# A change to a kernel

A Trainium2 kernel in raw Bass. Each change is traced through the code before it is run; then its result is given, and at the end why.

## The inputs

From the reference program:

~~~python
D_MODEL = 1024
BATCH = 1
SEQ = 512
DEPTH = 1
GDN_HEADS = 8
GDN_DK = 128
GDN_DV = 128
SSD_HEADS = 16
SSD_HEADDIM = 64
SSD_GROUPS = 2
SSD_STATE = 128
CONV_K = 4
CHUNK = 64
D_FF = 2816
FFN_CONV_K = 3
EPS = 1e-6
GDN_QK = GDN_HEADS * GDN_DK
GDN_V = GDN_HEADS * GDN_DV
SSD_D = SSD_HEADS * SSD_HEADDIM
SSD_BC = SSD_GROUPS * SSD_STATE
SSD_HPG = SSD_HEADS // SSD_GROUPS
MIX_WIDTH = GDN_V + SSD_D
GDN_CONV_CH = 2 * GDN_QK + GDN_V
SSD_CONV_CH = SSD_D + 2 * SSD_BC
IN_SPLITS = (GDN_QK, GDN_QK, GDN_V, GDN_V, GDN_HEADS, GDN_HEADS,
             SSD_D, SSD_D, SSD_BC, SSD_BC, SSD_HEADS)
D_IN_PROJ = sum(IN_SPLITS)
GRID_W = 64
CTX_LEN = 256
N_FOURIER_GROUPS = 4
FOURIER_GROUP_DIM = 128
FOURIER_WIDTH = N_FOURIER_GROUPS * FOURIER_GROUP_DIM
NA_HEADS = 8
HEAD_DIM = 64
NA_WIDTH = NA_HEADS * HEAD_DIM
IN_WIDTH = FOURIER_WIDTH + 3 * NA_WIDTH
WIN_ROWS = 8
WIN_COLS = 16
N_BRANCHES = 2
D_FF_2 = 4 * D_MODEL
ROPE_THETA = 10000.0
NORM_EPS = 1e-6
N_MOD = 6
def setup_inputs(seed=0):
    out = dict(first_inputs(seed))
    for name, value in second_inputs(seed + 1).items():
        if name != "x":
            out[name + "_2"] = value
    return out
def setup_inputs(seed=0):
    import zlib
    import numpy as np
    out = dict(_drawn_inputs(seed))
    spreads = {}
    factors = {'ssd_conv_b': 2.96,
     'ffn_conv_b': 3.436,
     'ctx_2': 4.15,
     'norm1_g_2': 8.0,
     'norm2_g_2': 12.384,
     'q_norm_g_2': 8.0,
     'k_norm_g_2': 8.0,
     'rpb_2': 8.0}
    for name, (base, spread) in spreads.items():
        noise = np.random.default_rng([zlib.crc32(name.encode()), seed]).standard_normal(out[name].shape)
        drawn = base * np.exp(spread * noise) if base else spread * noise
        out[name] = __import__('jax').numpy.asarray(drawn.astype(out[name].dtype))
    for name, factor in factors.items():
        out[name] = (out[name] * factor).astype(out[name].dtype)
    return out
~~~

## The kernel

This version passes the check below. Parts that the changes do not touch are left out, as marked.

~~~python
from contextlib import ExitStack
import concourse.bass as bass
import numpy as np
from concourse import mybir
F32 = mybir.dt.float32
F32R = mybir.dt.float32r
ACT = mybir.ActivationFunctionType
ALU = mybir.AluOpType
AX = mybir.AxisListType
ds = bass.ds
P = 128
T = 512
# ... lines 13 to 18 left out
CH = 36
Q0, K0, X0, V0, B0, C0 = 0, 8, 16, 24, 32, 34
# ... lines 21 to 30 left out
ORDER = [*range(X0, V0), *range(B0, CH), *range(K0, X0), *range(Q0, K0), *range(V0, B0)]
# ... lines 32 to 76 left out
    both = np.concatenate([np.cos(ang), -np.sin(ang[:, 1:T // 2])], 1) * scale
# ... lines 78 to 85 left out
FT_ = 0
# ... lines 87 to 151 left out
def program(nc, a, laid, cst, dft, gmod, gcum, gpad, gexp, moved, out):
    ctx = ExitStack()
    with ctx:
        def sb(name, shape, dt=F32):
            return ctx.enter_context(nc.sbuf_tensor(name, shape, dt))
        S = {}
        def sem(name):
            if name not in S:
                S[name] = ctx.enter_context(nc.semaphore(name))
            return S[name]
        WH = sb("w_high", [P, 2, 1024], F32R)
        WL = sb("w_low", [P, 2, 1024], F32R)
        with nc.sbuf_tensor("early", [P, 4096], F32) as E:
# ... lines 165 to 185 left out
        PS = ctx.enter_context(nc.psum_tensor("acc", [P, 8, 512], F32))
# ... lines 187 to 206 left out
        IDN, UPR, ONE, NOT = (C1[:, k * P:(k + 1) * P] for k in range(4))
        FT = arena(FT_, CH, T)
# ... lines 209 to 329 left out
        BC = E[:, 2 * T:3 * T]
# ... lines 331 to 349 left out
        DG = arena(B0 * T, 32, 32)
# ... lines 351 to 357 left out
        def z_gate(i):
            return arena(ZA_ + i * T, T) if i < 4 else FT[:, B0 + i - 4, :]
        def y_square_of(i):
            return FT[:, C0 + (i % 4 > 0), :]
        def y_rstd(g):
            return FT[:, B0 + g, :]
# ... lines 364 to 366 left out
        def each(v, n):
            return v.unsqueeze(1).to_broadcast([P, n, v.shape[1]])
# ... lines 369 to 511 left out
        def _(pe):
# ... lines 513 to 563 left out
                    for f in range(2):
                        m = tile_products(0, f, i)
                m.then_inc(sem("rows_done"), 1)
                for t in range(1, NT):
                    for f in range(2):
                        for i in range(4):
                            m = tile_products(t, f, i)
                        if f == 0 and t > 1:
                            between(t, m)
                    if t < NT - 1:
                        m.then_inc(sem("rows_done"), 1)
                m.then_inc(sem("w_used"), 4)
            def down(n0, a0, n, between, freed=None, order=range(NT)):
                row_block(0, n0, 0, a0, True, freed, tiles=order, used_by=order[-1])
                for j in range(1, 4):
                    row_block(0, n0 + j, j, a0, False)
                whole = (n - 4) // 4
                if whole > 2:
                    with pe.Fori(1, whole) as g:
                        for j in range(4):
                            row_block(g, n0 + j, j, a0, False)
                else:
                    for j in range(4, 4 * whole):
                        row_block(0, n0 + j, j, a0, False)
                for j in range(4 * whole, n - 4):
                    row_block(0, n0 + j, j, a0, False)
                last_rows(n0, a0, n, between)
            def turn_tile(x, bank):
                for k in range(KD):
                    m = pe.transpose(PS[:, bank + k // 4, (k % 4) * P:(k % 4 + 1) * P], x[:, k * P:(k + 1) * P], IDN)
                m.then_inc(sem("n_turned"), 1)
            pe.wait_ge(sem("consts_in"), 32)
            for t in range(NT):
                pe.wait_ge(sem("n_x"), t + 1)
                for k in range(KD - 1):
                    m = pe.transpose(PS[:, FIRST[k], t * P:(t + 1) * P], XN[:, t, k * P:(k + 1) * P], IDN)
                    if t == NT - 1:
                        m.then_inc(sem("n_turned"), 1)
            pe.wait_ge(sem("n_low"), 1)
            for t in range(NT):
                m = pe.transpose(PS[:, FIRST[KD - 1], t * P:(t + 1) * P], XN[:, t, (KD - 1) * P:KD * P], IDN)
            m.then_inc(sem("n_turned"), 1)
            def conv(n):
                if n > 17:
                    pe.wait_ge(sem("conv_step"), 3 * n + 3)
                elif n > 3:
                    pe.wait_ge(sem("conv_step"), 3 * n - 3)
                column_block(0, CONV_N + n, conv_bank(n), HH, HL, first=0 if n == 0 else None)
            for n in range(4):
                conv(n)
            pe.wait_ge(sem("params_in"), 96)
            for k in range(0, KD, 4):
                for n, h in enumerate((HH, HL)):
                    for g in range(4):
                        m = pe.matmul(PS[32 * g:32 * g + 32, 7, :], small_w[:, k + g, :], h[:, k + g, :].bitcast(F32),
                                      start=k + n == 0, stop=k + n == KD - 3)
            m.then_inc(sem("narrow"), 1)
            conv(4)
            pe.wait_ge(sem("narrow"), 2)
            for t in range(NT):
                m = pe.matmul(PS[:, 7, t * 32:(t + 1) * 32], narrow[:, t * P:(t + 1) * P], fourfold,
                              start=True, stop=True)
            m.then_inc(sem("proj_done"), 1)
            for n in range(5, 12):
                conv(n)
            pe.wait_ge(sem("logdec_ready"), 1)
            for c in range(NT):
                pe.matmul(PS[0:24, 6, c * P:(c + 1) * P], logdec[:, c, :], UPR, start=True, stop=True)
            pe.matmul(PS[:, 4, 0:96], UPR, logdec.rearrange("p a b -> p (a b)"), start=True, stop=True)
            pe.matmul(PS[:, 5, 0:96], ONE, logdec.rearrange("p a b -> p (a b)"), start=True, stop=True)\
                .then_inc(sem("cum_done"), 1)
            def state_turn(c):
                tc = slice(c * P, (c + 1) * P)
                if c:
                    pe.wait_ge(sem("s_state"), 2 * c)
                else:
                    pe.wait_ge(sem("conv_out"), SS_N)
                    pe.wait_ge(sem("cum_exp"), 3)
                for i in range(8):
                    pe.transpose(PS[:, 2 + i // 4, (i % 4) * P:(i % 4 + 1) * P], FT[:, X0 + i, tc], IDN)
# ... lines 644 to 650 stand in the diff
                tc = slice(c * P, (c + 1) * P)
                if c:
                    pe.wait_ge(sem("s_y"), 2 * c)
                pe.wait_ge(sem("s_x"), c + 1)
                pe.wait_ge(sem("s_m_even"), c + 1)
                pe.wait_ge(sem("s_m_odd"), c + 1)
                for g in range(2):
                    for i in range(4):
                        for e in range(2):
                            h = 2 * i + e
                            m = pe.matmul(PS[64 * e:64 * e + 64, 3 + 2 * g, i * P:(i + 1) * P],
                                          arena(TT_ + (8 * g + h) * PD, PD), weights(c, g)[:, h * P:(h + 1) * P],
                                          start=True, stop=True)
                for g in range(2 if c else 0):
                    for i in range(4):
                        m = pe.matmul(PS[:, 6 + g, i * P:(i + 1) * P], arena(SS_ + g * 512 + i * P, P),
                                      FT[:, C0 + g, tc], start=True, stop=True)
                if c < NT - 1:
                    pe.wait_ge(sem("s_x_late"), c + 1)
                for g in range(2 if c < NT - 1 else 0):
                    m = pe.matmul(PS[:, 2 + 2 * g, :], BC[:, g * P:(g + 1) * P], arena(NM_ + g * 512, 512),
                                  start=True, stop=True)
                m.then_inc(sem("s_sum"), 1)
            for c in range(NT):
                n = QK_N + 4 * c
                conv(n)
                state_turn(c)
                conv(n + 1)
                conv(n + 2)
                conv(n + 3)
                state_out(c)
            def sums(a):
                pe.wait_ge(sem("qk_square"), 4 * a + 4)
                for g in range(4):
                    m = pe.matmul(PS[32 * g:32 * g + 32, [2, 3, 4, 7][a], :], ONE[:, 0:32],
                                  squares_of(4 * a + g), start=True, stop=True)
                m.then_inc(sem("qk_sum"), 1)
            def sums_turn(a):
                pe.wait_ge(sem("qk_sum_out"), a + 1)
                for c in range(NT):
                    m = pe.transpose(PS[:, [5, 6, 2, 3][a], c * P:(c + 1) * P], sums_of(a)[:, c * P:(c + 1) * P], IDN)
                m.then_inc(sem("qk_turn"), 1)
            def gram(u):
                c, q = divmod(u, 2)
                tc = slice(c * P, (c + 1) * P)
                b = 2 + 2 * (u % 3)
                if u > 2:
                    pe.wait_ge(sem("d_gram_out"), u - 2)
                else:
                    pe.wait_ge(sem("qk_eps"), 2)
                for h in range(4):
                    pe.matmul(PS[:, b, h * P:(h + 1) * P], FT[:, K0 + 4 * q + h, tc],
                              FT[:, K0 + 4 * q + h, tc], start=True, stop=True)
                for h in range(4):
                    m = pe.matmul(PS[:, b + 1, h * P:(h + 1) * P], FT[:, K0 + 4 * q + h, tc],
                                  FT[:, Q0 + 4 * q + h, tc], start=True, stop=True)
                m.then_inc(sem("d_gram"), 1)
            def gated(i, halves=(0, 1), ks=None):
                if i < 2:
                    pe.wait_ge(sem("conv_step"), 3 * (CH + i) + 3)
                else:
                    pe.wait_ge(sem("z_silu"), i - 1)
                split_ready(0, Z_N + i)
                for k in range(4 * halves[0], 4 * halves[-1] + 4) if ks is None else ks:
                    c = slice(k * P, (k + 1) * P)
                    m = products(PS[:, i % 2, :], WH[:, (Z_N + i) % 2, c], WL[:, (Z_N + i) % 2, c],
                                 HH[:, k, :], HL[:, k, :], k == 0, k == KD - 1)
                if k == KD - 1:
                    m.then_inc(sem("w_used"), 1)
            def y_sums(g, i, last):
                pe.wait_ge(sem("y_square"), i + 1)
                if i % 4 == 0:
                    pe.wait_ge(sem("y_added"), [3, 5][g])
                m = pe.matmul(PS[:, 6 + g, :], ONE, y_square_of(i), start=i % 4 == 0, stop=last)
                if last:
                    m.then_inc(sem("y_sum"), 1)
            def merge_in_32():
                pe.wait_ge(sem("d_blocks"), 1)
                for n in range(32):
                    at = PSF[:, 1024 + 32 * n:1024 + 32 * n + 32]
# ... lines 731 to 760 left out
            def turn_kv(c, q):
# ... lines 762 to 770 left out
                if c < NT - 1:
                    for h in range(4):
                        pe.transpose(PS[:, b, h * P:(h + 1) * P], FT[:, K0 + 4 * q + h, tc], IDN)
                for h in range(4):
                    m = pe.transpose(PS[:, b + 1, h * P:(h + 1) * P], FT[:, V0 + 4 * q + h, tc], IDN)
                m.then_inc(sem("d_turned"), 1)
            def k_state(c, q):
                tc = slice(c * P, (c + 1) * P)
                pe.wait_ge(sem("d_state"), 2 * c - 1 + q)
                for h in range(4 * q, 4 * q + 4):
                    m = pe.matmul(PS[:, 4 + 3 * q, (h % 4) * P:(h % 4 + 1) * P], FT[:, K0 + h, tc], SD[:, h, :],
                                  start=True, stop=True)
                m.then_inc(sem("d_ks"), 1)
            def q_state(c, q):
                tc = slice(c * P, (c + 1) * P)
                pe.wait_ge(sem("d_vs"), 2 * c + q + 1)
                for h in range(4 * q, 4 * q + 4):
                    m = pe.matmul(PS[:, 3 + 3 * q, (h % 4) * P:(h % 4 + 1) * P], FT[:, Q0 + h, tc], SD[:, h, :],
# ... lines 789 to 1167 left out
        def _(act):
# ... lines 1169 to 1205 left out
                    kc = slice(k * P, (k + 1) * P)
                    m = f(XN[:, t, kc], PS[:, 2 * t, kc], ACT.Identity, scale=MODC[:, row, k:k + 1],
                          bias=MODC[:, row + 1, k:k + 1])
                m.then_inc(sem("n_even"), 1)
            def high_of(t, count):
                act.wait_ge(sem("n_even"), count)
                act.wait_ge(sem("n_odd"), count)
                f(HH[:, :, t * P:(t + 1) * P], XN[:, t, :].rearrange("p (k t) -> p k t", t=P), ACT.Copy)\
                    .then_inc(sem("n_high"), 1)
            def down(n0, a0, n, src, ready):
                for m in range(2, n):
                    ready(m)
                    act_split(0, m, a0, n0, src)
                    if m < n - 4:
                        split(0, n0 + m)
                    else:
                        split_last(n0 + m, m - (n - 4))
                if n0 + n < END_N:
                    for i in range(2):
                        split_next(n0 + n, i)
            act.preload_act_table_set("silu_and_others")
            norm(0, NT)
            split(0, 0)
            split(0, 1)
            act.wait_ge(sem("consts_in"), 32)
            first_high(lambda k: PAR[:, 1, 60 + k:61 + k])
            act.wait_ge(sem("params_in"), 96)
            f(cond[:, :, 0], PAR[:, 4, 64:72], ACT.Silu).then_inc(sem("cond"), 1)
            f(cond[:, :, 1], PAR[:, 4, 72:80], ACT.Silu).then_inc(sem("cond"), 1)
            def conv_in(n):
                split(0, CONV_N + n + 2)
                used(0, CONV_N + n)
                if n > 1:
                    act.wait_ge(sem("conv_out"), n - 1)
                f(tap(n), PS[:, conv_bank(n), :], ACT.Copy, scale=CW[:, 3 * CH + TAPS[n]:3 * CH + TAPS[n] + 1])\
                    .then_inc(sem("tap"), 1)
            def conv_post(n):
                act.wait_ge(sem("conv_step"), 6 + 3 * n + 3)
                f(FT[:, ORDER[n], :], tap(n), ACT.Silu, bias=CW[:, 4 * CH + TAPS[n]:4 * CH + TAPS[n] + 1])\
                    .then_inc(sem("conv_out"), 1)
            def conv(n):
                conv_in(n)
                if n:
                    conv_post(n - 1)
            for n in range(4):
                conv(n)
            act.wait_ge(sem("narrow"), 1)
            f(narrow, PS[:, 7, :], ACT.Copy).then_inc(sem("narrow"), 1)
            for n in range(4, 6):
                conv(n)
            act.preload_act_table_set("exp_and_others")
            act.wait_ge(sem("softplus"), 1)
            f(sp_e, sp_e, ACT.Exp, scale=-1.0).then_inc(sem("softplus"), 1)
            f(nega, head_log, ACT.Exp).then_inc(sem("softplus"), 1)
            f(beta, proj[:, :, 0:8], ACT.Exp, scale=-1.0).then_inc(sem("softplus"), 1)
            act.preload_act_table_set("silu_and_others")
            for n in range(6, 12):
                conv(n)
            act.wait_ge(sem("cum_done"), 1)
            f(cum_rows, PS[0:24, 6, :], ACT.Copy).then_inc(sem("cum_out"), 1)
            act.preload_act_table_set("exp_and_others")
            act.wait_ge(sem("cum_out"), 2)
            act.dma_start(gcum, cum_rows).then_inc(sem("rows_stored"), 16)
            f(ecum, ncum, ACT.Exp, scale=-1.0).then_inc(sem("cum_exp"), 1)
            f(edec, edec, ACT.Exp).then_inc(sem("cum_exp"), 1)
            f(etot, PS[:, 5, 0:96].rearrange("p (a b) -> p a b", b=24), ACT.Exp).then_inc(sem("cum_exp"), 1)
            act.preload_act_table_set("silu_and_others")
            conv_post(11)
            def state_exp(c):
                act.preload_act_table_set("exp_and_others")
                for g in range(2):
                    act.wait_ge(sem("s_diff"), 2 * c + g + 1)
                    f(weights(c, g), weights(c, g), ACT.Exp).then_inc(sem("s_exp"), 1)
                if c:
                    act.wait_ge(sem(f"s_fade_in{c % 2}"), 32 if c < 3 else 64)
                    f(arena(ER_[c % 2], 1024), arena(ER_[c % 2], 1024), ACT.Exp).then_inc(sem("s_fade"), 1)
                act.preload_act_table_set("silu_and_others")
            for c in range(NT):
                n = QK_N + 4 * c
                conv_in(n)
# ... lines 1286 to 1292 stand in the diff
                conv(n + 2)
                conv(n + 3)
                if c < NT - 1:
                    state_exp(c + 1)
            def squares_in(a):
                for i in range(4 * a, 4 * a + 4):
                    if a > 1:
                        act.wait_ge(sem("qk_sum"), a - 1)
                    f(squares_of(i), FT[:, (i + 8) % 16, :], ACT.Square).then_inc(sem("qk_square"), 1)
            def sums_out(a):
                act.wait_ge(sem("qk_sum"), a + 1)
                f(sums_of(a), PS[:, [2, 3, 4, 7][a], :], ACT.Copy).then_inc(sem("qk_sum_out"), 1)
            def decay(u):
                act.wait_ge(sem("d_masked"), u + 1)
                f(decays(u), decays(u), ACT.Exp).then_inc(sem("d_exp"), 1)
            def exps(*units):
                act.preload_act_table_set("exp_and_others")
                for u in units:
                    decay(u)
                act.preload_act_table_set("silu_and_others")
            conv(28)
            squares_in(0)
            squares_in(1)
            conv(29)
            sums_out(0)
            sums_out(1)
            squares_in(2)
            squares_in(3)
            conv(30)
            sums_out(2)
            sums_out(3)
            def diagonal(u):
                n = slice(4 * u, 4 * u + 4)
                act.wait_ge(sem("d_gram_out"), u + 1)
                for b in range(4):
                    m = f(DG[rows_of(b), n, :], GN[rows_of(b), n, 32 * b:32 * b + 32], ACT.Copy)
                m.then_inc(sem("d_diagonal"), 1)
            conv(31)
            conv(32)
            exps(0, 1, 2, 3)
            conv(33)
            conv(34)
            exps(4, 5, 6, 7)
            diagonal(0)
            diagonal(1)
            conv(35)
            conv_post(35)
            diagonal(2)
            diagonal(3)
            def gated(i):
                split(0, Z_N + i + 2)
                used(0, Z_N + i)
                if i < 8:
                    if i > 1:
                        act.wait_ge(sem("z_step"), i - 1)
                    f(z_temp(i), PS[:, i % 2, :], ACT.Silu).then_inc(sem("z_silu"), 1)
                else:
                    act.wait_ge(sem("z_step"), 8)
                    if i > 11:
                        act.wait_ge(sem("y_norm"), 8)
                    f(z_gate(i - 8), PS[:, i % 2, :], ACT.Silu).then_inc(sem("z_silu"), 1)
            def y_squares(i):
                act.wait_ge(sem("z_step"), i + 1)
                if i == 4:
                    act.wait_ge(sem("y_sum"), 1)
                elif i > 1:
                    act.wait_ge(sem("y_added"), i - 1 if i < 4 else i - 2)
                f(y_square_of(i), FT[:, X0 + i, :], ACT.Square).then_inc(sem("y_square"), 1)
            def y_rate(g):
                act.preload_act_table_set("natural_log_exp_and_others")
                act.wait_ge(sem("y_sum"), g + 1)
                f(y_rstd(g), PS[:, 6 + g, :], ACT.Ln, scale=1.0 / 512, bias=eps_col).then_inc(sem("y_ln"), 1)
                act.wait_ge(sem("y_ln"), 2 * g + 1)
                f(y_rstd(g), y_rstd(g), ACT.Exp, scale=-0.5).then_inc(sem("y_ln"), 1)
                act.preload_act_table_set("silu_and_others")
            gated(0)
            for u in range(4, 8):
                diagonal(u)
            gated(1)
            y_squares(0)
# ... lines 1373 to 1742 left out
        def _(dve):
# ... lines 1744 to 1857 left out
            step(tt(sp_x, proj[:, :, 8:32], each(head_bias, NT), ALU.add))
# ... lines 1859 to 1862 left out
            dve.wait_ge(sem("softplus"), 4)
            step(ts(sp_s, sp_e, 2.0, None, ALU.add))
            step(dve.reciprocal(sp_s, sp_s))
            step(tt(sp_s, sp_s, sp_e, ALU.mult))
            step(tt(sp_q, sp_s, sp_s, ALU.mult))
            step(ts(soft, sp_q, 1.0 / 17, 1.0 / 15, ALU.mult, ALU.add))
            for n in (13, 11, 9, 7, 5, 3, 1):
                if n in (13, 9, 5):
                    conv({13: 7, 9: 8, 5: 9}[n])
                step(tt(soft, soft, sp_q, ALU.mult))
                step(ts(soft, soft, 1.0 / n, None, ALU.add))
            step(tt(soft, soft, sp_s, ALU.mult))
            step(ts(sp_x, sp_x, 0.0, None, ALU.max))
            step(ts(nega, nega, -1.0, None, ALU.mult))
            conv(10)
            step(stt(soft, soft, 2.0, sp_x, ALU.mult, ALU.add))
            tt(logdec, soft, each(nega, NT), ALU.mult).then_inc(sem("logdec_ready"), 1)
            step(ts(beta, beta, 1.0, None, ALU.add))
            step(dve.reciprocal(beta, beta))
            split(0, CONV_N + 13)
            dve.wait_ge(sem("cum_done"), 1)
            cum = PS[:, 4, 0:96].rearrange("p (a b) -> p a b", b=24)
            step(ts(ncum, cum, -1.0, None, ALU.mult))
            tt(edec, PS[:, 5, 0:96].rearrange("p (a b) -> p a b", b=24), ncum, ALU.add)\
                .then_inc(sem("cum_out"), 1)
            taps(11)
            for e in range(2):
                m = dve.tensor_copy(skip_of[64 * e:64 * e + 64, :],
                                    skip_d.rearrange("p (i e) -> p i e", e=2)[64 * e:64 * e + 64, :, e])
            step(m)
            def wide(v, c, lo):
                return v[:, c, lo:lo + HS].unsqueeze(2).to_broadcast([P, HS, PD])
            xt = PS[:, 2:4, :].rearrange("p a b -> p (a b)").rearrange("p (h d) -> p h d", d=PD)
            def rate(v, c, g):
                return v[:, c, 8 + 8 * g:16 + 8 * g].unsqueeze(2).to_broadcast([P, 8, PD])
            def whole(b):
                return PS[:, b, :].rearrange("p (h d) -> p h d", d=PD)
            def y_scaled(c):
                y = arena(YS_, 2, T)
                dve.wait_ge(sem("s_fade"), c)
                step(tt(y, PS[:, 6:8, :], arena(ER_[c % 2], 2, T), ALU.mult))
                step(tt(y, y, PS[:, 3:7:2, :], ALU.add))
            def y_sum(c, g):
                tc = slice(c * P, (c + 1) * P)
                for i in range(4 * g, 4 * g + 4):
                    old = arena(YS_ + i * P, P) if c else PS[:, 3 + 2 * g, i % 4 * P:(i % 4 + 1) * P]
                    m = stt(FT[:, X0 + i, tc], FT[:, X0 + i, tc], skip_of[:, i:i + 1], old, ALU.mult, ALU.add)
                m.then_inc(sem("s_y"), 1)
            def state_step(c, g):
                st = arena(SS_ + g * 512, 8, PD)
                if c:
                    dve.wait_ge(sem("s_faded"), c)
                    tt(st, st, whole(2 + 2 * g), ALU.add).then_inc(sem("s_state"), 1)
                else:
                    dve.tensor_copy(st, whole(2 + 2 * g)).then_inc(sem("s_state"), 1)
            def state_out(c):
                dve.wait_ge(sem("s_sum"), c + 1)
                if c:
                    y_scaled(c)
                else:
                    y_sum(c, 0)
                if c < NT - 1:
                    state_step(c, 0)
                    state_step(c, 1)
                for g in range(1 if c == 0 else 0, 2):
                    y_sum(c, g)
            def differences(c):
                dve.wait_ge(sem("s_rows"), 16 * (c + 1))
                for g in range(2):
                    to = weights(c, g).rearrange("p (h t) -> p h t", t=P)
                    for h in range(8):
                        m = ts(to[:, h, :], rows_at(g)[:, h, :], ncum[:, c, 8 + 8 * g + h:9 + 8 * g + h], 0.0,
                               ALU.add, ALU.min)
                    m.then_inc(sem("s_diff"), 1)
            for c in range(NT):
                n = QK_N + 4 * c
                if c == 0:
                    dve.wait_ge(sem("cum_exp"), 3)
                else:
                    state_out(c - 1)
# ... lines 1943 to 1956 stand in the diff
                    differences(c + 1)
                conv(n + 3)
            state_out(NT - 1)
            def bank(b):
                return PS[:, b, :].rearrange("p (h t) -> p h t", t=P)
            def heads(v, c, q):
                return up_to(v[:, c, 4 * q:4 * q + 4], 4)
            def gram_out(u):
                c, q = divmod(u, 2)
                b = 2 + 2 * (u % 3)
                dve.wait_ge(sem("d_exp"), u + 1)
                dve.wait_ge(sem("d_gram"), u + 1)
                for h in range(4):
                    hc = slice(h * P, (h + 1) * P)
                    hh = 4 * q + h
                    stt(GN[:, 8 * c + hh, :], PS[:, b, hc], nrk[:, c, hh:hh + 1], decays(u)[:, hc],
                        ALU.mult, ALU.mult)
                    m = stt(GQ[:, 8 * c + hh, :], PS[:, b + 1, hc], rk[:, c, hh:hh + 1], decays(u)[:, hc],
                            ALU.mult, ALU.mult)
                m.then_inc(sem("d_gram_out"), 1)
            def sums_eps(half_, first):
                for i in range(2 * half_, 2 * half_ + 2):
                    dve.wait_ge(sem("qk_turn"), i + 1)
                    at = first + 4 * (i % 2)
                    m = ts(qks[:, :, at:at + 4],
                           PS[:, [5, 6, 2, 3][i], :].rearrange("p (c g k) -> p c g k", c=NT, k=32)[:, :, :, 0],
                           EPS, None, ALU.add)
                m.then_inc(sem("qk_eps"), 1)
            for n in range(V_N, 31):
                conv(n)
            sums_eps(0, 8)
            conv(31)
            sums_eps(1, 0)
            conv(32)
            dve.wait_ge(sem("qk_pow"), 1)
            rk = qkr[:, :, 8:16]
            step(tt(brk, rk, beta, ALU.mult))
            stt(nrk, brk, -1.0, rk, ALU.mult, ALU.mult)
            tt(irk, qks[:, :, 8:16], rk, ALU.mult)
            step(tt(kds, rk, edec[:, :, 0:8], ALU.mult))
            gram_out(0)
            gram_out(1)
            conv(33)
            gram_out(2)
            gram_out(3)
            conv(34)
            gram_out(4)
            gram_out(5)
            conv(35)
            gram_out(6)
            gram_out(7)
            ts(nbrk, brk, -1.0, None, ALU.mult)
            def gated(i):
                split(0, Z_N + i + 2)
            def normed(i):
                if i % 4 == 0:
                    dve.wait_ge(sem("y_ln"), 2 * (i // 4) + 2)
                stt(FT[:, X0 + i, :], FT[:, X0 + i, :], PAR[:, 1, 69 + i:70 + i], y_rstd(i // 4),
                    ALU.mult, ALU.mult).then_inc(sem("y_norm"), 1)
            def eliminate(first, last):
                for j in range(first, last, -1):
                    n = 32 - j
                    prod = PROD[:, 0:j * n].rearrange("p (a b) -> p a b", b=n)
                    step(tt(prod, BL[:, 32 * j:32 * j + j].unsqueeze(2).to_broadcast([P, j, n]),
                            BX[:, 32 * j + j:32 * j + 32].unsqueeze(1).to_broadcast([P, j, n]), ALU.mult))
                    x = BX.rearrange("p (a b) -> p a b", b=32)[:, 0:j, j:32]
                    step(tt(x, x, prod, ALU.add))
            gated(0)
            dve.wait_ge(sem("d_diagonal"), 8)
            step(dve.transpose(BL.rearrange("p (c r) -> p c r", r=32), DG.rearrange("p n c -> p c n")))
            dve.wait_ge(sem("d_zeros"), 1)
            step(dve.memset(BX[:, 0:1024:33], 1.0))
            gated(1)
            eliminate(31, 23)
            gated(2)
            eliminate(23, 18)
            gated(3)
            eliminate(18, 13)
            gated(4)
            eliminate(13, 7)
# ... lines 2037 to 2107 left out
            def o_gated(c, q):
                dve.wait_ge(sem("d_o_turned"), 3 * q + c + 1 if c < NT - 1 else 7 + q)
                dve.wait_ge(sem("z_silu"), 12 + 4 * q)
                z = ZQ if q == 0 else FT[:, B0:B0 + 4, :]
                stt(FT[:, V0 + 4 * q:V0 + 4 * q + 4, c * P:(c + 1) * P], bank((2 * c + 2) % 8 + q), PAR[:, 1, 68:69],
# ... lines 2113 to 2406 left out
            low_of(0, 19)
            def residual_half(f, stage, n0, done, before):
                if f == 0:
                    dve.wait_ge(sem("rows_done"), done)
                else:
                    dve.wait_ge(sem("w_used"), n0 + 2)
                fc = slice(f * 512, (f + 1) * 512)
                dve.wait_ge(sem("x_res"), before + f)
                step(tt(YT[:, fc], PS[:, 6 + f, :], WB[:, fc], ALU.mult))
                tt(X1[:, 3, fc], X1[:, 3, fc], YT[:, fc], ALU.add).then_inc(sem("x_res"), 1)
            residual_half(0, 2, M1_N, 10, 11)
            unit(2, 14)
            affine(1, 4, 20)
            residual_half(1, 2, M1_N, 10, 11)
            low_of(1, 20)
            affine(2, 4, 21)
            dve.wait_ge(sem("n_rstd"), 18)
            for f in range(2):
                fc = slice(f * 512, (f + 1) * 512)
                ts(XN[:, 3, fc], X1[:, 3, fc], rstd[:, 17:18], None, ALU.mult).then_inc(sem("n_x"), 1)
            low_of(2, 21)
            affine(3, 4, 23)
            for h in range(2):
                dve.wait_ge(sem("n_high"), 22 + h)
                tt(HL[:, 4 * h:4 * h + 4, 3 * P:T], XN[:, 3, 512 * h:512 * h + 512].rearrange("p (k t) -> p k t", t=P),
                   HH[:, 4 * h:4 * h + 4, 3 * P:T].bitcast(F32), ALU.subtract).then_inc(sem("n_low"), 1)
            M1 = arena(M1_, MF, T)
            def mlp(g, j):
                if isinstance(g, int) and g == MF // 4 - 1 and j == 3:
                    for i in range(2):
                        act_split(0, i, M2_A, M1)
                else:
                    split(g, M1_N + j + 2)
                dve.wait_ge(sem("mlp_relu"), 4 * g + j + 1)
                tt(M1[:, 4 * g + j, :], CT[:, j % 2, :], CT[:, j % 2, :], ALU.mult)\
                    .then_inc(sem("mlp_out"), 1)
            blocks(dve, MF, mlp, whole=1)
            split(0, M2_N + 1)
            down(M2_N, M2_A, MF, M1)
            dve.wait_ge(sem("wb_in"), 48)
            for t in range(3):
                residual(t, 3, END_N, False)
            for f in range(2):
                residual_half(f, 3, END_N, 4 * NT - 2, 4 * NT)
        @block.gpsimd
        def _(pool):
            own = [0]
            def step(ins):
                own[0] += 1
                ins.then_inc(sem("pool_own"), 1)
                pool.wait_ge(sem("pool_own"), own[0])
            def rstd_of(t):
                pool.wait_ge(sem("n_square"), t + 1)
                step(pool.tensor_scalar(meansq[:, t:t + 1], sumsq[:, t:t + 1], 1.0 / D, EPS, ALU.mult, ALU.add))
                pool.tensor_tensor(rstd[:, t:t + 1], meansq[:, t:t + 1], half[:, 0:1], ALU.pow)\
                    .then_inc(sem("n_rstd"), 1)
            def row_rstd(t):
                pool.wait_ge(sem("p_square"), t + 1)
                step(pool.tensor_scalar(meansq2[:, t:t + 1], sumsq2[:, t:t + 1], 1.0 / D, EPS, ALU.mult, ALU.add))
                pool.tensor_tensor(rstd2[:, t:t + 1], meansq2[:, t:t + 1], half[:, 0:1], ALU.pow)\
                    .then_inc(sem("p_rstd"), 1)
            pool.wait_ge(sem("dve_own"), 1)
            for t in range(NT):
                rstd_of(t)
            pad = E[0:120, 3 * T:3 * T + P]
            step(pool.memset(pad, 0.0))
            pool.dma_start(pad[:, 48:79], a["rpb_2"][0].rearrange("h r c -> (h r) c"))\
                .then_inc(sem("pool_moved"), 16)
            pool.wait_ge(sem("pool_moved"), 16)
            pool.dma_start(gpad.rearrange("h r c -> (h r) c"), pad).then_inc(sem("pool_moved"), 16)
            pool.wait_ge(sem("pool_moved"), 32)
            for h in range(AH_):
                src = bass.AP(gpad.tensor, h * 15 * P + 40, [[1, 16], [P, 15], [1, 32]])
                pool.dma_start(gexp[h], src).then_inc(sem("bias_wide"), 16)
            pool.wait_ge(sem("narrow"), 1)
            step(pool.memset(CDW[:, :, :], 0.0))
            pool.wait_ge(sem("cond"), 2)
            step(pool.memset(CDW[:, KD, 0:1], 1.0))
            pool.tensor_copy(CDW[:, 0:KD, 0:2], cond).then_inc(sem("cond"), 1)
            pool.wait_ge(sem("logdec_ready"), 1)
# ... lines 2487 to 2499 stand in the diff
                    pool.tensor_tensor(arena(NM_, HS, PD), arena(TT_, HS, PD),
                                       edec[:, c, 8:24].unsqueeze(2).to_broadcast([P, HS, PD]), ALU.mult)\
                        .then_inc(sem("s_x_late"), 1)
                    if c:
                        pool.wait_ge(sem("s_sum"), c + 1)
                        pool.tensor_tensor(arena(SS_, HS, PD), arena(SS_, HS, PD),
                                           etot[:, c, 8:24].unsqueeze(2).to_broadcast([P, HS, PD]), ALU.mult)\
                            .then_inc(sem("s_faded"), 1)
            pool.wait_ge(sem("qk_eps"), 1)
            pool.tensor_tensor(qkr[:, :, 8:16], qks[:, :, 8:16], half[:, 0:32].rearrange("p (a b) -> p a b", b=8),
                               ALU.pow).then_inc(sem("qk_pow"), 1)
            pool.wait_ge(sem("qk_sum"), 4)
            for u in range(8):
                c, q = divmod(u, 2)
                pool.wait_ge(sem(f"d_rows{u % 2}"), 16 * (u // 2 + 1))
                if u > 3:
                    pool.wait_ge(sem("d_gram_out"), u - 3)
                v = decays(u).rearrange("p (h t) -> p h t", t=P)
                step(pool.tensor_tensor(v, gram_rows(u).rearrange("p (h t) -> p h t", t=P),
                                        up_to(ncum[:, c, 4 * q:4 * q + 4], 4), ALU.add))
                pool.tensor_tensor(v, v, each(NOT, 4), ALU.add).then_inc(sem("d_masked"), 1)
            def z_times(i):
                pool.wait_ge(sem("z_silu"), i + 1)
                pool.tensor_tensor(FT[:, X0 + i, :], FT[:, X0 + i, :], z_temp(i), ALU.mult)\
                    .then_inc(sem("z_step"), 1)
            def y_add(i):
                pool.wait_ge(sem("y_square"), i + 1)
                if i % 4 > 1:
                    pool.wait_ge(sem("y_added"), i - 1 if i < 4 else i - 2)
                pool.tensor_tensor(y_square_of(0), y_square_of(0), y_square_of(i), ALU.add).then_inc(sem("y_added"), 1)
            pool.memset(BX, 0.0).then_inc(sem("d_zeros"), 1)
            z_times(0)
            pool.wait_ge(sem("d_gram_out"), 8)
            pool.memset(TL[0:32, :, 32:64], 0.0).then_inc(sem("d_zeros"), 1)
            z_times(1)
            z_times(2)
            pool.wait_ge(sem("qk_eps"), 2)
            pool.tensor_tensor(qkr[:, :, 0:8], qks[:, :, 0:8], half[:, 0:32].rearrange("p (a b) -> p a b", b=8),
                               ALU.pow).then_inc(sem("qk_pow"), 1)
            y_add(1)
            for i in range(3, 8):
                z_times(i)
                if i != 5:
                    y_add(i - 1)
            pool.wait_ge(sem("z_step"), 8)
            pool.wait_ge(sem("y_added"), 5)
            pool.wait_ge(sem("d_blocks"), 1)
            pool.tensor_copy(TL[32:64, :, 32:64], XT[32:64]).then_inc(sem("d_zeros"), 1)
            pool.wait_ge(sem("d_blocks"), 2)
            for b in range(2, 4):
                pool.wait_ge(sem("d_zeros"), b + 1)
                pool.tensor_copy(GN[rows_of(b), :, 32 * b:32 * b + 32], XI[rows_of(b)]).then_inc(sem("d_zeros"), 1)
            pool.wait_ge(sem("d_zeros"), 5)
            for i in range(2 * NT):
                c, q = divmod(i, 2)
                hs = slice(4 * q, 4 * q + 4)
                pool.wait_ge(sem("o_eps"), i + 1)
                pool.tensor_tensor(ors[:, c, hs], oss[:, c, hs], half[:, 0:4], ALU.pow)\
                    .then_inc(sem("o_pow"), 1)
            for t in (0, 4):
                row_rstd(t)
                rstd_of(4 if t == 0 else 10)
                row_rstd(t + 1)
                row_rstd(t + 2)
                rstd_of(5 if t == 0 else 11)
                rstd_of(6 if t == 0 else 12)
                row_rstd(t + 3)
                rstd_of(7 if t == 0 else 13)
                if t == 0:
                    rstd_of(8)
                    rstd_of(9)
            for n, name in enumerate(("q_norm_g_2", "k_norm_g_2")):
                pool.dma_start(qkg[:, n * DH:(n + 1) * DH], a[name].to_broadcast([P, DH]))\
                    .then_inc(sem("pool_moved"), 16)
            pool.wait_ge(sem("pool_moved"), 64)
            pool.tensor_scalar(qkg[:, 0:DH], qkg[:, 0:DH], DH ** -0.5, 0.0, ALU.mult, ALU.add)\
                .then_inc(sem("qkg_in"), 32)
            for i in range(10):
                pool.wait_ge(sem("qk_sumsq"), i + 1)
                step(pool.tensor_scalar(qkss[:, i, :], qkss[:, i, :], 1.0 / DH, EPS, ALU.mult, ALU.add))
# ... lines 2580 to 2631 left out
~~~

## The check

Each version is built for the chip and then run in the instruction-level simulator with its race detector on. The run must end, and the outputs must be finite and agree with the reference within bounds. A version can fail by a data race, a semaphore race, a deadlock, NaN or inf, wrong values, a read of memory that it has not written, or a refusal by the build. The simulator fills memory that was never written with NaN and refuses most reads of bytes that still belong to an earlier tile. The race detector takes semaphore waits and drains, with what follows from them, as order. Queue order serves between TensorE's matmuls and transposes, except in the row-tile case below; on another engine it does not order a compute instruction's write after an earlier compute instruction's read, whatever the distance. It also counts as data races, when nothing orders them, two engines on one PSUM bank and 32-partition quadrant, reads included; two matmuls from different row tiles of one tiling mode into one bank and quadrant; and two Pool instructions in which different Q7 cores both read or both write the same 16 partitions, the cores being counted from each operand's start partition. A wait on an engine's compute instruction covers its earlier compute instructions. Most reads of SBUF or PSUM bytes last written under another tensor's name are refused, padding included.

## Change 1, to the kernel above

~~~diff
--- before.py
+++ after.py
@@ -644,7 +644,7 @@
                 for g in range(2):
                     pe.transpose(PS[:, 4, g * P:(g + 1) * P], FT[:, B0 + g, tc], IDN)
                 for g in range(2):
-                    m = pe.matmul(PS[:, 4, (2 + g) * P:(3 + g) * P], FT[:, B0 + g, tc], FT[:, C0 + g, tc],
+                    m = pe.matmul(PS[:, 4, (3 - g) * P:(4 - g) * P], FT[:, B0 + g, tc], FT[:, C0 + g, tc],
                                   start=True, stop=True)
                 m.then_inc(sem("s_turned"), 1)
             def state_out(c):
@@ -1286,7 +1286,7 @@
                 if c:
                     conv_post(n - 1)
                 act.wait_ge(sem("s_turned"), c + 1)
-                f(BC, PS[:, 4, :], ACT.Copy).then_inc(sem("s_b_out"), 1)
+                f(BC[:, 0:3 * P], PS[:, 4, 0:3 * P], ACT.Copy).then_inc(sem("s_b_out"), 1)
                 conv(n + 1)
                 if c == 0:
                     state_exp(0)
@@ -1943,14 +1943,15 @@
                 conv(n)
                 dve.wait_ge(sem("s_turned"), c + 1)
                 tt(arena(TT_, HS, PD), xt, wide(soft, c, 8), ALU.mult).then_inc(sem("s_x"), 1)
+                tt(PS[:, 4, 3 * P:4 * P], PS[:, 4, 3 * P:4 * P], UPR, ALU.mult).then_inc(sem("s_masked"), 1)
                 if c == 0:
                     differences(0)
                 conv(n + 1)
                 dve.wait_ge(sem("s_exp"), 2 * c + 1)
-                dve.wait_ge(sem("s_cb"), c + 1)
+                dve.wait_ge(sem("s_masked"), c + 1)
                 for r in range(2):
                     o = weights(c, 0)[:, r * 512:(r + 1) * 512].rearrange("p (h t) -> p h t", t=P)
-                    m = tt(o, o, each(BC[:, 2 * P:3 * P], 4), ALU.mult)
+                    m = tt(o, o, each(PS[:, 4, 3 * P:4 * P], 4), ALU.mult)
                 m.then_inc(sem("s_m_even"), 1)
                 conv(n + 2)
                 if c < NT - 1:
@@ -2487,13 +2488,11 @@
             pool.wait_ge(sem("params_in"), 96)
             for c in range(NT):
                 pool.wait_ge(sem("s_b_out"), c + 1)
-                pool.tensor_tensor(BC[:, 2 * P:4 * P].rearrange("p (g t) -> p g t", t=P),
-                                   BC[:, 2 * P:4 * P].rearrange("p (g t) -> p g t", t=P), each(UPR, 2), ALU.mult)\
-                    .then_inc(sem("s_cb"), 1)
+                pool.tensor_tensor(BC[:, 2 * P:3 * P], BC[:, 2 * P:3 * P], UPR, ALU.mult).then_inc(sem("s_cb"), 1)
                 pool.wait_ge(sem("s_exp"), 2 * c + 2)
                 pool.wait_ge(sem("s_cb"), c + 1)
                 odd = weights(c, 1).rearrange("p (h t) -> p h t", t=P)
-                pool.tensor_tensor(odd, odd, each(BC[:, 3 * P:4 * P], 8), ALU.mult)\
+                pool.tensor_tensor(odd, odd, each(BC[:, 2 * P:3 * P], 8), ALU.mult)\
                     .then_inc(sem("s_m_odd"), 1)
                 if c < NT - 1:
                     pool.wait_ge(sem("s_x"), c + 1)
~~~

### Trace

1. The hunks, in order.
- TensorE `state_turn`: the two B·C products in bank 4 swap places. Group 0 goes to columns 3P:4P and group 1 to 2P:3P.
- ScalarE: the copy into `BC` shrinks to columns 0:3P of bank 4. It still increments `s_b_out`.
- VectorE: a new in-place `tt` multiplies `PS[:, 4, 3P:4P]` by `UPR` and increments the new semaphore `s_masked`. The wait on `s_cb` becomes a wait on `s_masked`. The two `s_m_even` products read bank 4 instead of `BC`.
- GpSimd: masks only `BC[:, 2P:3P]` and uses that block for the odd weights. `s_cb` and `s_m_odd` keep their counts.

2. Do the indices still pair each group with its product? For g = 0, `(3 - g) * P:(4 - g) * P` is 384:512. For g = 1 it is 256:384. The transposes still fill 0:128 and 128:256. All four outputs lie inside the 512 columns of bank 4 and are disjoint. Each matmul has `start=True, stop=True`, so nothing accumulates. VectorE multiplies `weights(c, 0)` by columns 384:512, which hold group 0. GpSimd multiplies `weights(c, 1)` by `BC[:, 2P:3P]`, the copy of columns 256:384, which hold group 1. Each product is masked by `UPR` once. TensorE `state_out` reads `BC[:, g * P:(g + 1) * P]` for g = 0, 1, which is inside the shortened copy. The pairing is right.

3. Is anything read unwritten? `BC[:, 3P:4P]` is no longer written, and both its printed uses, the GpSimd mask and the odd product, are gone from the diff. `PS[:, 4, 3P:4P]` is written by the g = 0 matmul under the tensor `acc`. `s_turned` rides on the later g = 1 matmul. The Trainium skill page "PSUM — Partial Sum Buffer" states that matmuls start and complete in program order, so that increment covers the g = 0 write.

4. Are the new operands legal? The mask instruction has one PSUM input, one SBUF input (`UPR`) and an fp32 PSUM output. The `s_m_even` products have `o` in SBUF and one broadcast PSUM input. The same page allows VectorE at most one tensor input from PSUM and 4-byte writes to PSUM, and both conditions hold. GpSimd touches only `BC`, `UPR` and `weights`, all in SBUF. One semaphore is added, against the 256 on the core, of which some are reserved. The full count cannot be formed from the printed lines.

5. The semaphore `s_masked`. VectorE increments it once per trip and waits for `c + 1`. With T = 512 and P = 128 the trips are c = 0 to 3, and the values are 1, 2, 3, 4. One instruction per trip feeds it, so each wait has exactly one increment that can meet it. The wait orders the in-place mask before the two reads of columns 384:512 on the same engine. `s_cb` keeps its single producer and its GpSimd wait. No cycle arises, since the mask needs only `s_turned`.

6. What left with `dve.wait_ge(sem("s_cb"), c + 1)`? That wait followed `pool.wait_ge(sem("s_b_out"), c + 1)`. It therefore placed VectorE after the ScalarE copy of bank 4 in trip c. No line in the hunk puts a wait on `s_b_out` or `s_cb` back on VectorE.

7. Does anything order the new mask against the ScalarE copy? Trip c = 0:
- TensorE raises `s_turned` to 1.
- ScalarE: `act.wait_ge(sem("s_turned"), c + 1)`, then `f(BC[:, 0:3 * P], PS[:, 4, 0:3 * P], ACT.Copy)`. This reads bank 4 on all 128 partitions.
- VectorE: `dve.wait_ge(sem("s_turned"), c + 1)`, then the `xt` product on banks 2 and 3, then `tt(PS[:, 4, 3 * P:4 * P], PS[:, 4, 3 * P:4 * P], UPR, ALU.mult)`. This reads and writes bank 4 on all 128 partitions.

One increment releases both engines. No wait stands between the VectorE wait on `s_turned` and the mask.

8. Could an earlier VectorE wait carry the order? Before the mask stand `dve.wait_ge(sem("cum_exp"), 3)` and `conv(n)` with n = `QK_N`. `cum_exp` comes from ScalarE activations issued before the loop, which is earlier than the copy. The VectorE `conv` body is left out. The printed ScalarE order is `conv_in(n)`, then the copy, then `conv(n + 1)`. The `tap` increment of `conv_in(n)` comes before the copy, so a wait on it covers nothing later.

9. Could the order run the other way, with the copy after the mask? Before the copy ScalarE waits in `conv_in(n)`, in `conv_post(n - 1)` for c > 0, and on `s_turned`. The `conv_step` value there, `6 + 3 * (n - 1) + 3`, belongs to convolution n − 1. VectorE issues the mask after its `conv(n)`, so that value is reached earlier. `s_masked` is waited on by VectorE alone, and `s_x` rides on the instruction before the mask. Nothing holds the copy back.

10. Do disjoint columns save it? The copy covers 0:384 and the mask covers 384:512, so no byte is shared. The check counts two engines on one PSUM bank and 32-partition quadrant as a data race, reads included. The PSUM page of the Trainium skill states that a different address in the same bank and quadrant still collides, ScalarE against VectorE included. All four quadrants of bank 4 are shared here. The pair is unordered at c = 0. At c = 1, 2 and 3 the same pair recurs with `s_turned` at 2, 3 and 4. This is a bank conflict.

11. The later VectorE reads of bank 4, for `s_m_even`, come after `dve.wait_ge(sem("s_exp"), 2 * c + 1)`. At c = 0 `state_exp(0)` follows the copy on ScalarE, so the wait covers the copy. At c ≥ 1 that increment comes from `state_exp(c)` at the end of trip c − 1, before the copy of trip c. Any cover would then lie in the left-out VectorE `conv(n + 1)`, which is not judged here.

12. Rewrites of bank 4. TensorE `state_out(c)` writes `PS[:, 2 + 2 * g, :]`, which is bank 4 for g = 1. It first waits on `s_m_even` ≥ c + 1, which covers the mask and both reads. It also waits on `s_m_odd` ≥ c + 1, which follows `s_b_out` through GpSimd and so covers the copy. `state_turn(c + 1)` comes later on the TensorE queue and waits on `s_state` ≥ 2(c + 1). Those lines order the rewrites.

13. Weighing. Indices, operands, semaphore counts and the TensorE rewrites all close. One fault stands on the printed lines. The ScalarE copy of `PS[:, 4, 0:3P]` and the new VectorE mask of `PS[:, 4, 3P:4P]` both start from `s_turned`, with no order between them on any schedule. The fault is first met at c = 0, before the open question of step 11. The version is expected to fail with a data race, a PSUM bank conflict on bank 4.

Verdict before the run: it fails with a data race (chance of passing: 3 in 100).

### Result

The version failed with a data race.

~~~text
PsumBankConflict: PSUM bank conflict (core 0): DVE READ(acc) and the earlier Activation READ(acc) both use PSUM bank 4, partitions 0-31, and nothing orders them: the earlier instruction is Activation instruction #66 and engine DVE is only synchronized with Activation instructions through #65.
Prior Instruction I-7947 : ACT Activation wait:S[s_turned]>=1 out=[dt.float32@early_set+1024:[[4096, 128], [1, 384]]] in=[dt.float32@acc_set+2048:[[4096, 128], [1, 384]], 0, 1, 0] func=ActivationFunctionType.Copy  update:S[s_b_out]++1
Current Instruction I-10166 : DVE TensorTensor out=[dt.float32@acc_set+2432:[[4096, 128], [1, 128]]] in=[dt.float32@acc_set+2432:[[4096, 128], [1, 128]], dt.float32@masks_set+128:[[512, 128], [1, 128]]] op=AluOpType.mult  update:S[s_masked]++1
~~~

## Trying a fix

Steps 7 and 10 found this: Activation instruction #66 is the copy of bank 4 that increments `s_b_out`, and the DVE TensorTensor updating `s_masked` is known to follow only #65. The mask needs a wait on `s_b_out` at `c + 1`, after `s_x` is issued.

~~~diff
--- before.py
+++ after.py
@@ -1944,4 +1944,5 @@
                 dve.wait_ge(sem("s_turned"), c + 1)
                 tt(arena(TT_, HS, PD), xt, wide(soft, c, 8), ALU.mult).then_inc(sem("s_x"), 1)
+                dve.wait_ge(sem("s_b_out"), c + 1)
                 tt(PS[:, 4, 3 * P:4 * P], PS[:, 4, 3 * P:4 * P], UPR, ALU.mult).then_inc(sem("s_masked"), 1)
                 if c == 0:
~~~

The copy increments `s_b_out` once per trip, so `c + 1` places the mask and both later reads of bank 4 after it in all four trips. The copy needs `s_turned` and convolution work that VectorE has likely issued by then, so a deadlock is unlikely. The remaining risk is an order that the removed `s_cb` wait gave through left-out lines; the printed rewrites are held by `s_m_even`, `s_m_odd` and `s_state`. Chance of passing: 88 in 100.

The patched version passed the check.

The run confirms that the `s_b_out` wait removes the conflict without a deadlock; the patched version was not run on a chip. The forecast's deadlock argument rested on left-out lines. The patch cures the fault. It also holds the VectorE work queued behind the mask until the ScalarE copy is done, although only the accesses to bank 4 need that order. Wait and mask could also stand together after `conv(n + 1)`, before the wait on `s_masked`; that is untested.

## Why change 1 failed

The rule is the check's: two engines on one PSUM bank and 32-partition quadrant need an order, reads included. Before the change VectorE formed the `s_m_even` products from `BC` after `s_cb`, and its read of bank 4 in `state_step(c, 1)` comes after a wait on `s_sum`. On a chip the error would be expected when the two accesses overlap in time (not run).

The trace in hindsight. Steps 7 and 10 decided it, and the message bears them out for c = 0. The run stopped there, so it does not test what step 10 says of c = 1, 2 and 3. Steps 8 and 9 rested in part on the left-out VectorE `conv` body, and the message settles them for c = 0. Step 11 left open whether the `s_m_even` reads of bank 4 are ordered after the copy for c ≥ 1. The failing run stopped earlier and does not settle it. In the patched version the added `s_b_out` wait precedes those reads, so that doubt is absent there.

To carry over. When a change moves work from an SBUF copy onto the PSUM original, list every access by another engine to the same bank and 32-partition quadrants, in this trip and in neighbouring ones, and find an order for each pair. A wait in either direction serves, and so does a chain of waits through other engines. A shared wait on the producer orders neither consumer against the other, and disjoint columns of one bank and quadrant do not remove the need for an order.
